# A change to a kernel

A Trainium2 kernel in Tile. Each change is traced through the code before it is run; then its result is given, and at the end why.

## The inputs

From the reference program:

~~~python
D_MODEL = 1024
BATCH = 1
SEQ = 256
DEPTH = 2
PLE_DIM = 256
HEAD_DIM = 64
DIFF_HEADS = 4
DIFF_QK = 2 * HEAD_DIM
DIFF_V = 2 * HEAD_DIM
FOX_HEADS = 4
FOX_DIM = HEAD_DIM
RET_HEADS = 4
RET_DIM = HEAD_DIM
WA = DIFF_HEADS * DIFF_V
WB = FOX_HEADS * FOX_DIM
WC = RET_HEADS * RET_DIM
MIX_WIDTH = WA + WB + WC
IN_SIZES = (DIFF_HEADS * DIFF_QK, DIFF_HEADS * DIFF_QK, WA, WB, WB, WB, FOX_HEADS, WC, WC, WC, WC)
IN_COLS = sum(IN_SIZES)
Q_BLOCK = 128
RET_CHUNK = 128
RET_THETA = 10000.0
D_FF_DENSE = 2816
N_EXPERTS = 8
TOP_K = 2
D_FF_EXPERT = 3584
N_DENSE = (DEPTH + 1) // 2
N_MOE = DEPTH // 2
EPS = 1e-6
NEG_INF = -1e30
kernel_name = "hymba_diff_fox_retnet_moe_trunk"
_drawn_inputs = setup_inputs
def setup_inputs(seed: int = 0) -> dict:
    key = jax.random.key(seed)
    ks = jax.random.split(key, 26)
    f32 = jnp.float32
    def nrm(k, shape, scale):
        return jax.random.normal(k, shape, f32) * scale
    def gain(k, shape):
        return 1.0 + 0.05 * jax.random.normal(k, shape, f32)
    return {
        "x": nrm(ks[0], (BATCH, SEQ, D_MODEL), 1.0),
        "p": nrm(ks[1], (DEPTH, BATCH, SEQ, PLE_DIM), 1.0),
        "norm_mix": gain(ks[2], (DEPTH, D_MODEL)),
        "w_in": nrm(ks[3], (DEPTH, D_MODEL, IN_COLS), D_MODEL ** -0.5),
        "b_forget": 3.0 + 0.5 * jax.random.normal(ks[4], (DEPTH, FOX_HEADS), f32),
        "lambda_q1": nrm(ks[5], (DEPTH, HEAD_DIM), 0.1),
        "lambda_k1": nrm(ks[6], (DEPTH, HEAD_DIM), 0.1),
        "lambda_q2": nrm(ks[7], (DEPTH, HEAD_DIM), 0.1),
        "lambda_k2": nrm(ks[8], (DEPTH, HEAD_DIM), 0.1),
        "diff_subln": gain(ks[9], (DEPTH, DIFF_V)),
        "ret_gn": gain(ks[10], (DEPTH, WC)),
        "w_out": nrm(ks[11], (DEPTH, MIX_WIDTH, D_MODEL), MIX_WIDTH ** -0.5),
        "norm_ffn": gain(ks[12], (DEPTH, D_MODEL)),
        "dense_w_gate": nrm(ks[13], (N_DENSE, D_MODEL, D_FF_DENSE), D_MODEL ** -0.5),
        "dense_w_up": nrm(ks[14], (N_DENSE, D_MODEL, D_FF_DENSE), D_MODEL ** -0.5),
        "dense_w_down": nrm(ks[15], (N_DENSE, D_FF_DENSE, D_MODEL), D_FF_DENSE ** -0.5),
        "router": nrm(ks[16], (N_MOE, D_MODEL, N_EXPERTS), D_MODEL ** -0.5),
        "moe_w_gate": nrm(ks[17], (N_MOE, N_EXPERTS, D_MODEL, D_FF_EXPERT), D_MODEL ** -0.5),
        "moe_w_up": nrm(ks[18], (N_MOE, N_EXPERTS, D_MODEL, D_FF_EXPERT), D_MODEL ** -0.5),
        "moe_w_down": nrm(ks[19], (N_MOE, N_EXPERTS, D_FF_EXPERT, D_MODEL), D_FF_EXPERT ** -0.5),
        "ple_norm": gain(ks[20], (DEPTH, D_MODEL)),
        "ple_gate": nrm(ks[21], (DEPTH, D_MODEL, D_MODEL), D_MODEL ** -0.5),
        "ple_proj": nrm(ks[22], (DEPTH, PLE_DIM, D_MODEL), PLE_DIM ** -0.5),
        "final_norm": gain(ks[23], (D_MODEL,)),
    }
def setup_inputs(seed=0):
    import zlib
    import numpy as np
    out = dict(_drawn_inputs(seed))
    spreads = {}
    factors = {'ple_norm': 4.411}
    for name, (base, spread) in spreads.items():
        noise = np.random.default_rng([zlib.crc32(name.encode()), seed]).standard_normal(out[name].shape)
        drawn = base * np.exp(spread * noise) if base else spread * noise
        out[name] = __import__('jax').numpy.asarray(drawn.astype(out[name].dtype))
    for name, factor in factors.items():
        out[name] = (out[name] * factor).astype(out[name].dtype)
    return out
~~~

## The kernel

This version passes the check below. Parts that the changes do not touch are left out, as marked.

~~~python
import math
from contextlib import ExitStack
import numpy as np
import concourse.bass as bass
import concourse.tile as tile
from concourse import mybir
from concourse.bass import ds
from concourse._compat import with_exitstack
FT = mybir.dt.float32
FR = mybir.dt.float32r
I32 = mybir.dt.int32
AF = mybir.ActivationFunctionType
OP = mybir.AluOpType
PSUM = bass.MemoryType.PSUM
D = 1024
S = 256
NT = 2
KD = D // 128
DEPTH = 2
PLE = 256
FD = 2816
FE = 3584
NE = 8
CAP = 128
EPS = 1e-6
NEG = -1e30
QA, KA, VA, QB, KB, VB, FB, QC, KC, VC, GC, END = 0, 512, 1024, 1536, 1792, 2048, 2304, 2308, 2564, 2820, 3076, 3332
_WIDTHS = [("ident", 128), ("mask", 384), ("tri", 128), ("cos", 256), ("sin", 256), ("decay", 4 * 256),
           ("slots", 128), ("below", 64), ("crow", 3), ("experts", 8)]
_AT = {}
# ... lines 31 to 34 left out
NCONST = _n
WMAX = 8 * 260
def _constants():
    c = np.zeros((128, NCONST), np.float32)
    def put(name, a):
        lo, hi = _AT[name]
        c[:, lo:hi] = np.asarray(a, np.float64).reshape(128, hi - lo)
# ... lines 42 to 53 left out
        for w, sc in ((0, 1.0), (1, 0.125)):
# ... lines 55 to 76 left out
def hymba_trunk(ctx: ExitStack, tc: tile.TileContext, A: dict, out: bass.AP, stop=None, cap=CAP, dump=None):
    nc = tc.nc
    V, G, ACT, PE = nc.vector, nc.gpsimd, nc.scalar, nc.tensor
    pool = lambda name, bufs=1, **k: ctx.enter_context(tc.tile_pool(name=name, bufs=bufs, **k))
    scoped = lambda name, bufs=1, side="left": tc.tile_pool(name=name, bufs=bufs, side=side, reuse_waits="tile")
    cp = pool("consts")
    small = pool("small", 4)
    psum = pool("psum", 4, space=PSUM)
    gp = pool("gains", 1)
    def mmtile():
        return psum.tile([128, 512], FT, name="mm", tag="mm")
    def aux():
        return psum.tile([128, 512], FT, name="aux", tag="aux")
    h = cp.tile([128, NT, D], FT, name="h")
    ident = cp.tile([128, 128], FT, name="ident")
    mhalf = cp.tile([128, 8], FT, name="mhalf")
    G.memset(mhalf, -0.5)
    ones = cp.tile([128, 128], FT, name="ones")
    G.memset(ones, 1.0)
    C = {}
    def load(t, src):
        nc.sync.dma_start(t, src)
        return t
    def const(name, p):
        lo, hi = _AT[name]
        C[name] = load(p.tile([128, hi - lo], FT, name="c_" + name), A["consts"][:, lo:hi])
        return C[name]
    def bcast(row, n, p, name, **k):
        return load(p.tile([128, n], FT, name=name, **k),
                    bass.AP(tensor=row.tensor, offset=row.offset, ap=[[0, 128], [1, n]]))
    load(h[:, 0], A["x"][0, :128, :])
    gain_0 = bcast(A["norm_mix"][0], D, gp, "gain")
    load(ident, A["consts"][:, _AT["ident"][0]:_AT["ident"][1]])
    load(h[:, 1], A["x"][0, 128:, :])
    work = pool("work", 1)
    class Ring:
        def __init__(self, p, raw, parts):
            self.p, self.raw, self.parts = p, raw, parts
            self.more, self.n = None, 0
        def widen(self, p, raw):
            self.more, self.extra, self.n = p, raw, 0
        def unit(self, src, nk, n):
            p, bufs = self.p, self.raw
            if self.more is not None:
                at, all_ = self.n % (self.raw + self.extra), self.raw + self.extra
                if (at + 1) * self.extra // all_ > at * self.extra // all_:
                    p, bufs = self.more, self.extra
                self.n += 1
            r = p.tile([128, WMAX], FT, name="raw", tag="raw", bufs=bufs)
            v = r[:, :nk * n].rearrange("p (k n) -> p k n", k=nk)
            load(v, src.rearrange("(k p) n -> p k n", p=128))
            hi = self.p.tile([128, WMAX], FR, name="whi", tag="whi", bufs=self.parts)
            lo = self.p.tile([128, WMAX], FR, name="wlo", tag="wlo", bufs=self.parts)
            hv = hi[:, :nk * n].rearrange("p (k n) -> p k n", k=nk)
            lv = lo[:, :nk * n].rearrange("p (k n) -> p k n", k=nk)
            for k in (slice(0, nk // 2), slice(nk // 2, nk)):
                ACT.copy(hv[:, k], v[:, k])
                V.tensor_tensor(lv[:, k], v[:, k], hv[:, k].bitcast(FT), op=OP.subtract)
            return hv, lv
    def mm(o, a, b, start, stop):
        PE.matmul(o, a, b, start=start, stop=stop, skip_group_check=True)
    def tok_mm(o, x, ks, unit, n0, n, t, start, stop):
        xh, xl = x
        wh, wl = unit
        r = slice(t * 128, (t + 1) * 128)
        for j, k in enumerate(ks):
            mm(o, xh[:, k, r], wh[:, j, n0:n0 + n], start and j == 0, False)
            mm(o, xl[:, k, r], wh[:, j, n0:n0 + n], False, False)
        for j, k in enumerate(ks):
            mm(o, xh[:, k, r], wl[:, j, n0:n0 + n], False, stop and j == len(ks) - 1)
    def col_mm(o, x, ks, unit, c0, start, stop):
        xh, xl = x
        wh, wl = unit
        c = slice(c0, c0 + 128)
        for j, k in enumerate(ks):
            mm(o, wh[:, j, c], xh[:, k, :], start and j == 0, False)
            mm(o, wh[:, j, c], xl[:, k, :], False, False)
        for j, k in enumerate(ks):
            mm(o, wl[:, j, c], xh[:, k, :], False, stop and j == len(ks) - 1)
    def split(hi, lo, src):
        ACT.copy(hi, src)
        V.tensor_tensor(lo, src, hi.bitcast(FT), op=OP.subtract)
    def rsqrt_mean(ss, n, scale=1.0):
        v = small.tile([128, 8], FT, name="rs_v")
        r = small.tile([128, 8], FT, name="rs_r")
        G.tensor_scalar(v[:, :n], ss, scale, EPS, op0=OP.mult, op1=OP.add)
        G.tensor_tensor(r[:, :n], v[:, :n], mhalf[:, :n], op=OP.pow)
        return r
    HALF = (slice(0, 512), slice(512, 1024))
    sums = {}
    def squares(t, n):
        if t not in sums:
            sums[t] = small.tile([128, 2], FT, name="rms_ss")
        sq = work.tile([128, 512], FT, name="sq")
        ACT.activation(sq, h[:, t, HALF[n]], AF.Square, accum_out=sums[t][:, n:n + 1])
    def add_h(t, n, a):
        V.tensor_tensor(h[:, t, HALF[n]], h[:, t, HALF[n]], a, op=OP.add)
        squares(t, n)
    def rms_rows(t, g, o, done=None):
        ss = sums.pop(t)
        tot = small.tile([128, 1], FT, name="rms_tot")
        G.tensor_tensor(tot, ss[:, 0:1], ss[:, 1:2], op=OP.add)
        r = rsqrt_mean(tot, 1, 1.0 / D)
        for n in range(2):
            V.scalar_tensor_tensor(o[:, HALF[n]], h[:, t, HALF[n]], r[:, :1], g[:, HALF[n]], op0=OP.mult, op1=OP.mult)
            if done:
                done(n)
    def turn(src, x, t, k0=0, n=4):
        ps = aux()
        for j in range(n):
            PE.transpose(ps[:, j * 128:(j + 1) * 128], src[:, j * 128:(j + 1) * 128], ident)
        v = ps[:, :n * 128].rearrange("p (k n) -> p k n", k=n)
        r = slice(t * 128, (t + 1) * 128)
        split(x[0][:, k0:k0 + n, r], x[1][:, k0:k0 + n, r], v)
    def gain(row):
        return bcast(row, D, gp, "gain")
    def new_x(p):
        xh = p.tile([128, KD, S], FR, name="xh", tag="xh")
        xl = p.tile([128, KD, S], FR, name="xl", tag="xl")
        return xh, xl
    def norm_turned(p, xnp, g):
        x = new_x(p)
        for t in range(NT):
            xn = xnp.tile([128, D], FT, name="xn", tag="xn")
            rms_rows(t, g, xn, lambda n: turn(xn[:, HALF[n]], x, t, 4 * n))
        return x
    for t in range(NT):
        for n in range(2):
            squares(t, n)
    def mixer(i, ring, xp, xnp, mp, wk):
        win = A["w_in"][i]
        g = gain_0 if i == 0 else gain(A["norm_mix"][i])
        x = norm_turned(xp, xnp, g)
        lam_init = 0.8 - 0.6 * math.exp(-0.3 * i)
        K = {}
        def tok_chunks(*chunks):
            work = []
            for c0, n, evict in chunks:
                if n > 260:
                    us = [(ring.unit(win[kk * 512:(kk + 1) * 512, c0:c0 + n], 4, n), range(4 * kk, 4 * kk + 4))
                          for kk in range(2)]
                else:
                    us = [(ring.unit(win[:, c0:c0 + n], 8, n), range(8))]
                work.append((n, evict, us))
                constants(c0)
            for t in range(NT):
                for n, evict, us in work:
                    ps = mmtile()
                    for j, (u, ks) in enumerate(us):
                        tok_mm(ps[:, :n], x, ks, u, 0, n, t, j == 0, j == len(us) - 1)
                    evict(t, ps)
        def constants(c0):
            if c0 == VB:
                if i == 0:
                    const("tri", cp)
                K["crow"] = const("crow", mp)
                K["cos"], K["sin"] = const("cos", mp), const("sin", mp)
            elif c0 == QC:
                K["mask"] = const("mask", mp)
                K["decay"] = const("decay", mp)
            elif c0 == VC:
                K["rgn"] = bcast(A["ret_gn"][i], 256, mp, "rgn")
                diff_lambda()
        def col_half(c0, o, half):
            u = ring.unit(win[:, c0 + half * 256:c0 + half * 256 + 256], 8, 256)
            for j in range(2):
                ps = mmtile()
                col_mm(ps[:, :S], x, range(8), u, j * 128, True, True)
                ACT.copy(o[:, 2 * half + j], ps[:, :S])
        otok = [xnp.tile([128, D], FT, name="xn", tag="xn") for t in range(NT)]
        def softmax_head(q, k, s, extra=None):
# ... lines 248 to 252 left out
            nz = wk.tile([128, 384], FT, name="nz")
            nm = small.tile([128, 2], FT, name="nm")
# ... lines 255 to 257 left out
            e = wk.tile([128, 384], FT, name="e", bufs=6)
# ... lines 259 to 262 left out
        def turn_w(w):
            ps = aux()
            for j in range(3):
                PE.transpose(ps[:, j * 128:(j + 1) * 128], w[:, j * 128:(j + 1) * 128], ident)
            wt = wk.tile([128, 384], FT, name="wt")
            ACT.copy(wt, ps[:, :384])
            return wt
        def av(o, wt, v, c0, n):
            c = slice(c0, c0 + n)
            mm(o[:, 0], wt[:, :128], v[:, 0, c], True, True)
            mm(o[:, 1], wt[:, 128:256], v[:, 0, c], True, False)
            mm(o[:, 1], wt[:, 256:], v[:, 1, c], False, True)
        va = mp.tile([128, NT, 512], FT, name="va")
        qa = mp.tile([128, 4, S], FT, name="qa")
        ka = mp.tile([128, 4, S], FT, name="ka")
        def diff_lambda():
            lq = mp.tile([128, 4, 64], FT, name="lq")
# ... lines 280 to 284 left out
            ls = small.tile([128, 2], FT, name="ls")
            le = small.tile([128, 2], FT, name="le")
            nlam = mp.tile([128, 1], FT, name="nlam")
            lj = wk.tile([128, 64], FT, name="lj", bufs=1)
# ... lines 289 to 294 left out
        def diff_scores(p):
            s = small.tile([128, 4], FT, name="ds")
# ... lines 297 to 308 left out
        def diff_out(p):
# ... lines 310 to 313 left out
            ss = small.tile([128, 2], FT, name="dss")
            for t in range(NT):
                sq = wk.tile([128, 128], FT, name="sq", bufs=1)
# ... lines 317 to 321 left out
        vb = mp.tile([128, NT, 256], FT, name="vb")
        fb = mp.tile([128, NT, 4], FT, name="fb")
        qkb = mp.tile([128, 4, S], FT, name="qkb")
        def vb_evict(t, ps):
            ACT.copy(vb[:, t], ps[:, :256])
            V.tensor_tensor(fb[:, t], ps[:, 256:260], bf, op=OP.add)
        def fox_rows():
            fz = small.tile([128, NT, 4], FT, name="fz", bufs=1)
            fe = small.tile([128, NT, 4], FT, name="fe", bufs=1)
# ... lines 331 to 336 left out
            sp = wk.tile([128, 2, NT, 4, 32], FT, name="rot_a", bufs=1)
# ... lines 338 to 342 left out
            for z in range(2):
# ... lines 344 to 349 left out
                rh = wk.tile([128, S], FR, name="row_h", bufs=1)
                row = mp.tile([128, S], FR, name=f"row{z}")
                ACT.copy(rh, ps[:, :S])
                rt = wk.tile([128, S], FT, name="row_t", bufs=1)
# ... lines 354 to 356 left out
        def fox_scores(hd):
            r = slice(64 * (hd % 2), 64 * (hd % 2) + 64)
            rr = slice(32 * hd, 32 * hd + 4)
            s = small.tile([128, 2], FT, name="fs", bufs=4)
            e = softmax_head(qkb[r, hd // 2], qkb[r, 2 + hd // 2], s, (K["row", 0][rr], K["row", 1][rr]))
            V.reciprocal(s, s)
            K["e", hd] = e, s
        def fox_out(hd):
            e, s = K.pop(("e", hd))
            wt = turn_w(e)
            ps = aux()
            o = ps[:, :128].rearrange("p (t n) -> p t n", t=NT)
            av(o, wt, vb, hd * 64, 64)
            for t in range(NT):
                V.tensor_scalar(otok[t][:, 512 + hd * 64:576 + hd * 64], o[:, t], s[:, t:t + 1], None, op0=OP.mult)
        qkc = mp.tile([128, 4, S], FT, name="qkc")
        vc = mp.tile([128, NT, 256], FT, name="vc")
        gc = mp.tile([128, NT, 256], FT, name="gc")
        oc = mp.tile([128, NT * 4, 64], FT, name="oc")
        def rotate(t, ps):
# ... lines 377 to 379 left out
            a = wk.tile([128, 2, 4, 64], FT, name="rot_a", bufs=1)
            b = wk.tile([128, 2, 4, 64], FT, name="rot_b", bufs=1)
# ... lines 382 to 393 left out
        def ret_scores(hd):
            dec = K["decay"].rearrange("p (h n) -> p h n", h=4)
            r = slice(64 * (hd % 2), 64 * (hd % 2) + 64)
            q, k = qkc[r, hd // 2], qkc[r, 2 + hd // 2]
            ps = aux()
            mm(ps[:, :256], k[:, :128], q, True, True)
            mm(ps[:, 256:384], k[:, 128:], q[:, 128:], True, True)
            at = wk.tile([128, 384], FT, name="at", bufs=4)
            V.tensor_tensor(at[:, :256], ps[:, :256], dec[:, hd], op=OP.mult)
            V.tensor_tensor(at[:, 256:], ps[:, 256:384], dec[:, hd, :128], op=OP.mult)
            K["at", hd] = at
        def ret_out():
# ... lines 406 to 410 left out
            mu = small.tile([128, 8], FT, name="mu", bufs=1)
# ... lines 412 to 414 left out
            sq = wk.tile([128, 2, 4, 64], FT, name="rot_b", bufs=1).rearrange("p w h d -> p (w h) d")
            ACT.activation(sq, oc, AF.Square)
            va8 = small.tile([128, 8], FT, name="va8", bufs=1)
# ... lines 418 to 423 left out
        def gc_evict(t, ps):
            ACT.activation(gc[:, t], ps[:, :256], AF.Silu)
# ... lines 426 to 458 left out
        for t in range(NT):
            V.tensor_tensor(otok[t][:, 768:], oc[:, 4 * t:4 * t + 4].rearrange("p g n -> p (g n)"), gc[:, t],
                            op=OP.mult)
        wout = A["w_out"][i]
        y = [[mmtile() for n in range(2)] for t in range(NT)]
        ox = new_x(xp)
        ks_ = (4, 6, 0, 2)
        for k in ks_:
            u = ring.unit(wout[k * 128:(k + 2) * 128, :], 2, D)
            for t in range(NT):
                turn(otok[t][:, k * 128:(k + 2) * 128], ox, t, k, 2)
                for n in range(2):
                    tok_mm(y[t][n], ox, range(k, k + 2), u, n * 512, 512, t, k == ks_[0], k == ks_[-1])
                    if k == ks_[-1]:
                        add_h(t, n, y[t][n])
    def ple_rows(i, ring, pp, wk):
        pt = wk.tile([128, NT, PLE], FT, name="ptok", bufs=1)
        for t in range(NT):
            load(pt[:, t], A["p"][i, 0, t * 128:(t + 1) * 128, :])
        px = (wk.tile([128, 2, S], FR, name="pxh", bufs=1), wk.tile([128, 2, S], FR, name="pxl", bufs=1))
        for t in range(NT):
            turn(pt[:, t], px, t, 0, 2)
        u = ring.unit(A["ple_proj"][i], 2, D)
        for t in range(NT):
            for n in range(2):
                ps = mmtile()
                tok_mm(ps, px, range(2), u, n * 512, 512, t, True, True)
                ACT.copy(pp[:, t, n * 512:(n + 1) * 512], ps)
    def ple(i, ring, xp, xnp, pp, wk):
        g = gain(A["ple_norm"][i])
        x = norm_turned(xp, xnp, g)
        w = A["ple_gate"][i]
        for n in range(2):
            us = [ring.unit(w[kk * 512:(kk + 1) * 512, n * 512:(n + 1) * 512], 4, 512) for kk in range(2)]
            for t in range(NT):
                ps = mmtile()
                for kk in range(2):
                    tok_mm(ps, x, range(4 * kk, 4 * kk + 4), us[kk], 0, 512, t, kk == 0, kk == 1)
                c = slice(n * 512, (n + 1) * 512)
                sg = wk.tile([128, 512], FT, name="ple_sg")
                ACT.activation(sg, ps, AF.Sigmoid)
                V.tensor_tensor(sg, sg, pp[:, t, c], op=OP.mult)
                add_h(t, n, sg)
    def dense(ring, xp, xnp, fp, between):
        g = gain(A["norm_ffn"][0])
        x = norm_turned(xp, xnp, g)
        wg, wu, wd = A["dense_w_gate"][0], A["dense_w_up"][0], A["dense_w_down"][0]
        y = [[aux() for n in range(2)] for t in range(NT)]
        NF = FD // 256
        prev = None
        def down(f, hx):
            u = ring.unit(wd[f * 256:(f + 1) * 256, :], 2, D)
            for t in range(NT):
                for n in range(2):
                    tok_mm(y[t][n], hx, range(2), u, n * 512, 512, t, f == 0, f == NF - 1)
                    if f == NF - 1:
                        add_h(t, n, y[t][n])
        for f in range(NF):
# ... lines 517 to 519 left out
            hx = (fp.tile([128, 2, S], FR, name="hh"), fp.tile([128, 2, S], FR, name="hl"))
            if f == 0:
                for t in range(NT):
                    for z in range(2):
                        tok_mm(ps[t][:, z * 256:(z + 1) * 256], x, range(8), us[z], 0, 256, t, True, True)
            else:
                for z in range(2):
                    for j in range(2):
                        col_mm(ps[j][:, z * 256:(z + 1) * 256], x, range(8), us[z], j * 128, True, True)
            for j in range(2):
                sg = fp.tile([128, S], FT, name="sg")
                ACT.activation(sg, ps[j][:, :256], AF.Silu)
                V.tensor_tensor(sg, sg, ps[j][:, 256:], op=OP.mult)
                if f == 0:
                    turn(sg, hx, j, 0, 2)
                else:
                    split(hx[0][:, j], hx[1][:, j], sg)
            if f > 0:
                down(f - 1, prev)
            prev = hx
        down(NF - 1, prev)
        between()
    def moe(ring, ep, between):
        g = gain(A["norm_ffn"][1])
        xrow = ep.tile([128, NT, D], FT, name="xrow", bufs=1)
        rt = ep.tile([128, KD, NE], FT, name="router", bufs=1)
        load(rt, A["router"][0].rearrange("(k p) e -> p k e", p=128))
        slots = const("slots", ep)
        below = const("below", ep).rearrange("p (e j) -> p e j", e=NE)
        lg = ep.tile([128, NT, NE], FT, name="lg", bufs=1)
        rank = ep.tile([128, NT, NE], FT, name="rank", bufs=1)
        sel = ep.tile([128, NT, NE], FT, name="sel", bufs=1)
        gate = ep.tile([128, NT, NE], FT, name="gate", bufs=1)
        slot = ep.tile([128, NT, NE], FT, name="slot", bufs=1)
        s1 = ep.tile([128, 4], FT, name="s1", bufs=1)
        for t in range(NT):
            xn = xrow[:, t]
            xt = ep.tile([128, KD, 128], FT, name="xt_e", tag=("yxh", "yxl")[t], bufs=1)
            def turned(n):
                ps = aux()
                for j in range(4):
                    PE.transpose(ps[:, j * 128:(j + 1) * 128], xn[:, (4 * n + j) * 128:(4 * n + j + 1) * 128], ident)
                ACT.copy(xt[:, 4 * n:4 * n + 4], ps.rearrange("p (k n) -> p k n", k=4))
            rms_rows(t, g, xn, turned)
            ps = aux()
            for k in range(KD):
                mm(ps[:, :NE], xt[:, k], rt[:, k], k == 0, k == KD - 1)
            l = lg[:, t]
            V.tensor_copy(l, ps[:, :NE])
            cmp = ep.tile([128, 2, NE, NE], FT, name="cmp", bufs=2)
            lj = l[:, None, :].to_broadcast([128, NE, NE])
            li = l[:, :, None].to_broadcast([128, NE, NE])
            V.tensor_tensor(cmp[:, 0], lj, li, op=OP.is_gt)
            V.tensor_tensor(cmp[:, 1], lj, li, op=OP.is_equal)
            V.tensor_tensor(cmp[:, 1], cmp[:, 1], below, op=OP.mult)
            V.tensor_tensor(cmp[:, 0], cmp[:, 0], cmp[:, 1], op=OP.add)
            V.tensor_reduce(rank[:, t], cmp[:, 0], axis=mybir.AxisListType.X, op=OP.add)
            V.tensor_scalar(sel[:, t], rank[:, t], 2.0, None, op0=OP.is_lt)
            V.tensor_reduce(s1[:, t:t + 1], l, axis=mybir.AxisListType.X, op=OP.max, negate=True)
            ex = ep.tile([128, NE], FT, name="ex", bufs=2)
            ACT.activation(ex, l, AF.Exp, bias=s1[:, t:t + 1])
            V.scalar_tensor_tensor(ex, ex, 1.0, sel[:, t], op0=OP.mult, op1=OP.mult, accum_out=s1[:, 2 + t:3 + t])
            V.reciprocal(s1[:, 2 + t:3 + t], s1[:, 2 + t:3 + t])
            V.tensor_scalar(gate[:, t], ex, s1[:, 2 + t:3 + t], None, op0=OP.mult)
        between()
        ps = aux()
        tri = C["tri"]
        mm(ps[:, :NE], tri, sel[:, 0], True, True)
        mm(ps[:, NE:2 * NE], ones[:, :128], sel[:, 0], True, False)
        mm(ps[:, NE:2 * NE], tri, sel[:, 1], False, True)
        mm(ps[:, 2 * NE:3 * NE], ones[:, :128], sel[:, 0], True, False)
        mm(ps[:, 2 * NE:3 * NE], ones[:, :128], sel[:, 1], False, True)
        for t in range(NT):
            V.tensor_tensor(slot[:, t], sel[:, t], ps[:, t * NE:(t + 1) * NE], op=OP.mult)
        V.tensor_scalar(slot, slot, -1.0, None, op0=OP.add)
        cmax = ep.tile([128, 1], FT, name="cmax", bufs=1)
        cmax_i = ep.tile([1, 1], I32, name="cmax_i", bufs=1)
        V.tensor_reduce(cmax, ps[:, 2 * NE:3 * NE], axis=mybir.AxisListType.X, op=OP.max)
        V.tensor_copy(cmax_i, cmax[0:1])
        wg, wu, wd = A["moe_w_gate"][0], A["moe_w_up"][0], A["moe_w_down"][0]
        NF = FE // 512
        def rows(w, e, r0, n, c):
            if isinstance(e, int):
                return w[e, r0:r0 + n, c]
            return w[ds(e, 1), r0:r0 + n, c].rearrange("o r c -> (o r) c")
        def prepare(col, n):
            pe = ep.tile([128, NT, 128], FT, name="pe")
            for t in range(NT):
                if n < 128:
                    V.memset(pe[:, t, n:], 0.0)
                V.tensor_scalar(pe[:, t, :n], slots[:, :n], col(t), None, op0=OP.is_equal)
            xg = (ep.tile([128, KD, 128], FR, name="xgh"), ep.tile([128, KD, 128], FR, name="xgl"))
            for k0 in (0, 4):
                ps = aux()
                for j in range(4):
                    k = k0 + j
                    for t in range(NT):
                        mm(ps[:, j * 128:(j + 1) * 128], xrow[:, t, k * 128:(k + 1) * 128], pe[:, t],
                           t == 0, t == NT - 1)
                split(xg[0][:, k0:k0 + 4], xg[1][:, k0:k0 + 4], ps.rearrange("p (k n) -> p k n", k=4))
            ps = aux()
            for t in range(NT):
                PE.transpose(ps[:, t * 128:(t + 1) * 128], pe[:, t], ident)
            pt = ep.tile([128, NT, 128], FR, name="pt")
            ACT.copy(pt, ps[:, :256].rearrange("p (t n) -> p t n", t=NT))
            return xg, pt
        def gate_up(e, f, xg):
            c = slice(f * 512, (f + 1) * 512)
            ps = []
            for w in (wg, wu):
                p1 = mmtile()
                for kk in range(2):
                    u = ring.unit(rows(w, e, kk * 512, 512, c), 4, 512)
                    tok_mm(p1, xg, range(4 * kk, 4 * kk + 4), u, 0, 512, 0, kk == 0, kk == 1)
                ps.append(p1)
            sg = ep.tile([128, 512], FT, name="sg")
            ACT.activation(sg, ps[0], AF.Silu)
            V.tensor_tensor(sg, sg, ps[1], op=OP.mult)
            return sg
        def down(e, f, sg, y):
            hx = (ep.tile([128, 4, 128], FR, name="hxh"), ep.tile([128, 4, 128], FR, name="hxl"))
            turn(sg, hx, 0, 0)
            for kk in range(2):
                u = ring.unit(rows(wd, e, f * 512 + kk * 256, 256, slice(0, D)), 2, D)
                for n in range(2):
                    tok_mm(y[n], (hx[0][:, 2 * kk:2 * kk + 2], hx[1][:, 2 * kk:2 * kk + 2]), range(2), u, n * 512,
                           512, 0, f == 0 and kk == 0, f == NF - 1 and kk == 1)
        def scatter(y, pt, gcol):
            yx = (ep.tile([128, D], FR, name="yxh", tag="yxh", bufs=1), ep.tile([128, D], FR, name="yxl", tag="yxl", bufs=1))
            for n in range(2):
                c = slice(n * 512, (n + 1) * 512)
                split(yx[0][:, c], yx[1][:, c], y[n])
            for t in range(NT):
                for n in range(2):
                    c = slice(n * 512, (n + 1) * 512)
                    ps = aux()
                    for z in range(2):
                        mm(ps, pt[:, t], yx[z][:, c], z == 0, z == 1)
                    V.scalar_tensor_tensor(h[:, t, c], ps, gcol(t), h[:, t, c], op0=OP.mult, op1=OP.add)
        class Job:
            def __init__(self, e, col, n, gcol):
                self.e, self.col, self.n, self.gcol = e, col, n, gcol
                self.y = None
            def prepare(self):
                self.xg, self.pt = prepare(self.col, self.n)
            def down(self, f, sg):
                if f == 0:
                    self.y = [aux() for n in range(2)]
                down(self.e, f, sg, self.y)
                if f == NF - 1:
                    scatter(self.y, self.pt, self.gcol)
        def run(jobs):
            jobs[0].prepare()
            pend = None
            for n, job in enumerate(jobs):
                for f in range(NF):
                    sg = gate_up(job.e, f, job.xg)
                    if pend is not None:
                        pend[0].down(*pend[1:])
                    pend = (job, f, sg)
                    if f == NF - 3 and n + 1 < len(jobs):
                        jobs[n + 1].prepare()
            pend[0].down(*pend[1:])
        run([Job(e, lambda t, e=e: slot[:, t, e:e + 1], cap, lambda t, e=e: gate[:, t, e:e + 1]) for e in range(NE)])
        experts = const("experts", ep)
        ei = ep.tile([128, 1], FT, name="ei", bufs=1)
        hot = ep.tile([128, NE], FT, name="hot", bufs=1)
        se = ep.tile([128, NT, 2], FT, name="se", bufs=1)
        V.memset(ei, 0.0)
        n_max = nc.values_load(cmax_i[0:1, 0:1], min_val=0, max_val=S)
        with tc.If(n_max > cap):
            with tc.For_i(0, NE, 1) as e:
                V.tensor_scalar(hot, experts, ei, None, op0=OP.is_equal)
                V.tensor_scalar(ei, ei, 1.0, None, op0=OP.add)
                for t in range(NT):
                    for z, src in ((0, slot), (1, gate)):
                        hj = ep.tile([128, NE], FT, name="hj", bufs=2)
                        V.scalar_tensor_tensor(hj, hot, 1.0, src[:, t], op0=OP.mult, op1=OP.mult,
                                               accum_out=se[:, t, z:z + 1])
                for s0 in range(cap, S, 128):
                    sc = ep.tile([128, NT], FT, name="sc", bufs=2)
                    V.tensor_scalar(sc, se[:, :, 0], float(-s0), None, op0=OP.add)
                    run([Job(e, lambda t: sc[:, t:t + 1], min(128, S - s0), lambda t: se[:, t, 1:2])])
    def store():
        for t in range(NT):
            nc.sync.dma_start(out[0, t * 128:(t + 1) * 128, :], h[:, t])
    ring = Ring(pool("ring"), 4, 3)
    with scoped("xt", 2, "right") as xp, scoped("xn", 2, "right") as xnp:
        for i in range(DEPTH):
            with scoped(f"mix{i}") as mp, scoped(f"mixw{i}", 2) as wk:
                mixer(i, ring, xp, xnp, mp, wk)
            if stop == f"mix{i}":
                return store()
            if i == 0:
                with scoped("ffn", 2) as fp, scoped("ple0") as pl:
                    pp = pl.tile([128, NT, D], FT, name="pp")
                    dense(ring, xp, xnp, fp, lambda: ple_rows(0, ring, pp, fp))
                    if stop == "ffn0":
                        return store()
                    ple(0, ring, xp, xnp, pp, fp)
                    if stop == "ple0":
                        return store()
    with scoped("ringB") as rp, scoped("ple1") as pl:
        ring.widen(rp, 5)
        pp = pl.tile([128, NT, D], FT, name="pp")
        with scoped("moe", 2, "right") as ep:
            moe(ring, ep, lambda: ple_rows(1, ring, pp, ep))
        if stop == "moe":
            return store()
        with scoped("xt1", 1, "right") as xp, scoped("xn1", 2, "right") as xnp:
            for t in range(NT):
                for n in range(2):
                    squares(t, n)
            ple(1, ring, xp, xnp, pp, xnp)
            g = gain(A["final_norm"])
            for t in range(NT):
                o = xnp.tile([128, D], FT, name="xn", tag="xn")
                rms_rows(t, g, o, lambda n: nc.sync.dma_start(out[0, t * 128:(t + 1) * 128, HALF[n]], o[:, HALF[n]]))
_INS = ['x', 'p', 'norm_mix', 'w_in', 'b_forget', 'lambda_q1', 'lambda_k1', 'lambda_q2', 'lambda_k2', 'diff_subln',
        'ret_gn', 'w_out', 'norm_ffn', 'dense_w_gate', 'dense_w_up', 'dense_w_down', 'router', 'moe_w_gate',
        'moe_w_up', 'moe_w_down', 'ple_norm', 'ple_gate', 'ple_proj', 'final_norm']
_OUTS = [((1, S, D), 'float32')]
def kernel(**inputs):
    import concourse.bacc as _bacc
    from concourse.bass_utils import run_bass_kernel_spmd as _run
    nc = _bacc.Bacc("TRN2", target_bir_lowering=False, num_devices=1)
    arrays, aps = {}, {}
    for name in _INS + ["consts"]:
        a = _constants() if name == "consts" else np.ascontiguousarray(inputs[name])
        arrays[f"in_{name}_dram"] = a
        aps[name] = nc.dram_tensor(f"in_{name}_dram", a.shape, mybir.dt.from_np(a.dtype), kind="ExternalInput").ap()
    shape, dtype = _OUTS[0]
    o = nc.dram_tensor("out_0_dram", shape, mybir.dt.from_np(np.dtype(dtype)), kind="ExternalOutput").ap()
# ... lines 753 to 757 left out
~~~

## The check

Each version is built for the chip and then run in the instruction-level simulator with its race detector on. The run must end, and the outputs must be finite and agree with the reference within bounds. A version can fail by a data race, a semaphore race, a deadlock, NaN or inf, wrong values, a read of memory that it has not written, or a refusal by the build. The simulator fills memory that was never written with NaN and refuses most reads of bytes that still belong to an earlier tile. Tile gives a tile its slot at its first write; tiles of one tag take their slots in the order in which the code first writes them, while other ready work may be reordered; a deadlock over slots is found when the kernel is built.

## Change 1, to the kernel above

~~~diff
--- before.py
+++ after.py
@@ -104,10 +104,17 @@
     def bcast(row, n, p, name, **k):
         return load(p.tile([128, n], FT, name=name, **k),
                     bass.AP(tensor=row.tensor, offset=row.offset, ap=[[0, 128], [1, n]]))
-    load(h[:, 0], A["x"][0, :128, :])
-    gain_0 = bcast(A["norm_mix"][0], D, gp, "gain")
+    HALF = (slice(0, 512), slice(512, 1024))
+    def load_x(t):
+        for n in range(2):
+            load(h[:, t, HALF[n]], A["x"][0, t * 128:(t + 1) * 128, HALF[n]])
+    g_row = gp.tile([128, D], FT, name="gain")
+    load(g_row[0:1], A["norm_mix"][0:1])
+    load_x(0)
     load(ident, A["consts"][:, _AT["ident"][0]:_AT["ident"][1]])
-    load(h[:, 1], A["x"][0, 128:, :])
+    gain_0 = [aux() for n in range(2)]
+    for n in range(2):
+        PE.matmul(gain_0[n], ones[0:1], g_row[0:1, HALF[n]], start=True, stop=True)
     work = pool("work", 1)
     class Ring:
         def __init__(self, p, raw, parts):
@@ -115,7 +122,7 @@
             self.more, self.n = None, 0
         def widen(self, p, raw):
             self.more, self.extra, self.n = p, raw, 0
-        def unit(self, src, nk, n):
+        def fetch(self, src, nk, n, pieces=1):
             p, bufs = self.p, self.raw
             if self.more is not None:
                 at, all_ = self.n % (self.raw + self.extra), self.raw + self.extra
@@ -124,7 +131,13 @@
                 self.n += 1
             r = p.tile([128, WMAX], FT, name="raw", tag="raw", bufs=bufs)
             v = r[:, :nk * n].rearrange("p (k n) -> p k n", k=nk)
-            load(v, src.rearrange("(k p) n -> p k n", p=128))
+            w = src.rearrange("(k p) n -> p k n", p=128)
+            for j in range(pieces):
+                k = slice(j * nk // pieces, (j + 1) * nk // pieces)
+                load(v[:, k], w[:, k])
+            return v, nk, n
+        def unit(self, src, nk, n):
+            v, nk, n = self.fetch(src, nk, n) if not isinstance(src, tuple) else src
             hi = self.p.tile([128, WMAX], FR, name="whi", tag="whi", bufs=self.parts)
             lo = self.p.tile([128, WMAX], FR, name="wlo", tag="wlo", bufs=self.parts)
             hv = hi[:, :nk * n].rearrange("p (k n) -> p k n", k=nk)
@@ -162,7 +175,6 @@
         G.tensor_scalar(v[:, :n], ss, scale, EPS, op0=OP.mult, op1=OP.add)
         G.tensor_tensor(r[:, :n], v[:, :n], mhalf[:, :n], op=OP.pow)
         return r
-    HALF = (slice(0, 512), slice(512, 1024))
     sums = {}
     def squares(t, n):
         if t not in sums:
@@ -178,9 +190,11 @@
         G.tensor_tensor(tot, ss[:, 0:1], ss[:, 1:2], op=OP.add)
         r = rsqrt_mean(tot, 1, 1.0 / D)
         for n in range(2):
-            V.scalar_tensor_tensor(o[:, HALF[n]], h[:, t, HALF[n]], r[:, :1], g[:, HALF[n]], op0=OP.mult, op1=OP.mult)
+            gn = g[n] if isinstance(g, list) else g[:, HALF[n]]
+            V.scalar_tensor_tensor(o[:, HALF[n]], h[:, t, HALF[n]], r[:, :1], gn, op0=OP.mult, op1=OP.mult)
             if done:
                 done(n)
+        return r
     def turn(src, x, t, k0=0, n=4):
         ps = aux()
         for j in range(n):
@@ -200,10 +214,7 @@
             xn = xnp.tile([128, D], FT, name="xn", tag="xn")
             rms_rows(t, g, xn, lambda n: turn(xn[:, HALF[n]], x, t, 4 * n))
         return x
-    for t in range(NT):
-        for n in range(2):
-            squares(t, n)
-    def mixer(i, ring, xp, xnp, mp, wk):
+    def mixer(i, ring, xp, xnp, mp, wk, first=None, after=None):
         win = A["w_in"][i]
         g = gain_0 if i == 0 else gain(A["norm_mix"][i])
         x = norm_turned(xp, xnp, g)
@@ -216,7 +227,8 @@
                     us = [(ring.unit(win[kk * 512:(kk + 1) * 512, c0:c0 + n], 4, n), range(4 * kk, 4 * kk + 4))
                           for kk in range(2)]
                 else:
-                    us = [(ring.unit(win[:, c0:c0 + n], 8, n), range(8))]
+                    src = first if first is not None and c0 == VB else win[:, c0:c0 + n]
+                    us = [(ring.unit(src, 8, n), range(8))]
                 work.append((n, evict, us))
                 constants(c0)
             for t in range(NT):
@@ -471,6 +483,8 @@
                     tok_mm(y[t][n], ox, range(k, k + 2), u, n * 512, 512, t, k == ks_[0], k == ks_[-1])
                     if k == ks_[-1]:
                         add_h(t, n, y[t][n])
+                        if after:
+                            after(t, n)
     def ple_rows(i, ring, pp, wk):
         pt = wk.tile([128, NT, PLE], FT, name="ptok", bufs=1)
         for t in range(NT):
@@ -540,10 +554,8 @@
         down(NF - 1, prev)
         between()
     def moe(ring, ep, between):
-        g = gain(A["norm_ffn"][1])
+        g = gain_1
         xrow = ep.tile([128, NT, D], FT, name="xrow", bufs=1)
-        rt = ep.tile([128, KD, NE], FT, name="router", bufs=1)
-        load(rt, A["router"][0].rearrange("(k p) e -> p k e", p=128))
         slots = const("slots", ep)
         below = const("below", ep).rearrange("p (e j) -> p e j", e=NE)
         lg = ep.tile([128, NT, NE], FT, name="lg", bufs=1)
@@ -553,19 +565,12 @@
         slot = ep.tile([128, NT, NE], FT, name="slot", bufs=1)
         s1 = ep.tile([128, 4], FT, name="s1", bufs=1)
         for t in range(NT):
-            xn = xrow[:, t]
-            xt = ep.tile([128, KD, 128], FT, name="xt_e", tag=("yxh", "yxl")[t], bufs=1)
-            def turned(n):
-                ps = aux()
-                for j in range(4):
-                    PE.transpose(ps[:, j * 128:(j + 1) * 128], xn[:, (4 * n + j) * 128:(4 * n + j + 1) * 128], ident)
-                ACT.copy(xt[:, 4 * n:4 * n + 4], ps.rearrange("p (k n) -> p k n", k=4))
-            rms_rows(t, g, xn, turned)
             ps = aux()
             for k in range(KD):
-                mm(ps[:, :NE], xt[:, k], rt[:, k], k == 0, k == KD - 1)
+                mm(ps[:, :NE], hT[:, k, t * 128:(t + 1) * 128], rg[:, k], k == 0, k == KD - 1)
+            r = rms_rows(t, g, xrow[:, t])
             l = lg[:, t]
-            V.tensor_copy(l, ps[:, :NE])
+            V.tensor_scalar(l, ps[:, :NE], r[:, :1], None, op0=OP.mult)
             cmp = ep.tile([128, 2, NE, NE], FT, name="cmp", bufs=2)
             lj = l[:, None, :].to_broadcast([128, NE, NE])
             li = l[:, :, None].to_broadcast([128, NE, NE])
@@ -581,7 +586,6 @@
             V.scalar_tensor_tensor(ex, ex, 1.0, sel[:, t], op0=OP.mult, op1=OP.mult, accum_out=s1[:, 2 + t:3 + t])
             V.reciprocal(s1[:, 2 + t:3 + t], s1[:, 2 + t:3 + t])
             V.tensor_scalar(gate[:, t], ex, s1[:, 2 + t:3 + t], None, op0=OP.mult)
-        between()
         ps = aux()
         tri = C["tri"]
         mm(ps[:, :NE], tri, sel[:, 0], True, True)
@@ -639,12 +643,13 @@
         def down(e, f, sg, y):
             hx = (ep.tile([128, 4, 128], FR, name="hxh"), ep.tile([128, 4, 128], FR, name="hxl"))
             turn(sg, hx, 0, 0)
-            for kk in range(2):
-                u = ring.unit(rows(wd, e, f * 512 + kk * 256, 256, slice(0, D)), 2, D)
-                for n in range(2):
-                    tok_mm(y[n], (hx[0][:, 2 * kk:2 * kk + 2], hx[1][:, 2 * kk:2 * kk + 2]), range(2), u, n * 512,
-                           512, 0, f == 0 and kk == 0, f == NF - 1 and kk == 1)
-        def scatter(y, pt, gcol):
+            us = [None, None]
+            for kk, n in ((0, 0), (0, 1), (1, 0), (1, 1)) if f < NF - 1 else ((0, 0), (1, 0), (0, 1), (1, 1)):
+                if us[kk] is None:
+                    us[kk] = ring.unit(rows(wd, e, f * 512 + kk * 256, 256, slice(0, D)), 2, D)
+                tok_mm(y[n], (hx[0][:, 2 * kk:2 * kk + 2], hx[1][:, 2 * kk:2 * kk + 2]), range(2), us[kk], n * 512,
+                       512, 0, f == 0 and kk == 0, f == NF - 1 and kk == 1)
+        def scatter(y, pt, gcol, last):
             yx = (ep.tile([128, D], FR, name="yxh", tag="yxh", bufs=1), ep.tile([128, D], FR, name="yxl", tag="yxl", bufs=1))
             for n in range(2):
                 c = slice(n * 512, (n + 1) * 512)
@@ -656,9 +661,12 @@
                     for z in range(2):
                         mm(ps, pt[:, t], yx[z][:, c], z == 0, z == 1)
                     V.scalar_tensor_tensor(h[:, t, c], ps, gcol(t), h[:, t, c], op0=OP.mult, op1=OP.add)
+                    if last:
+                        squares(t, n)
+        between()
         class Job:
-            def __init__(self, e, col, n, gcol):
-                self.e, self.col, self.n, self.gcol = e, col, n, gcol
+            def __init__(self, e, col, n, gcol, last=False):
+                self.e, self.col, self.n, self.gcol, self.last = e, col, n, gcol, last
                 self.y = None
             def prepare(self):
                 self.xg, self.pt = prepare(self.col, self.n)
@@ -667,12 +675,20 @@
                     self.y = [aux() for n in range(2)]
                 down(self.e, f, sg, self.y)
                 if f == NF - 1:
-                    scatter(self.y, self.pt, self.gcol)
-        def run(jobs):
+                    scatter(self.y, self.pt, self.gcol, self.last)
+        def run_alone(job):
+            job.prepare()
+            for f in range(NF):
+                job.down(f, gate_up(job.e, f, job.xg))
+        def run(jobs, at, overflow):
             jobs[0].prepare()
             pend = None
             for n, job in enumerate(jobs):
                 for f in range(NF):
+                    if f == 0 and n == at:
+                        pend[0].down(*pend[1:])
+                        pend = None
+                        overflow()
                     sg = gate_up(job.e, f, job.xg)
                     if pend is not None:
                         pend[0].down(*pend[1:])
@@ -680,34 +696,63 @@
                     if f == NF - 3 and n + 1 < len(jobs):
                         jobs[n + 1].prepare()
             pend[0].down(*pend[1:])
-        run([Job(e, lambda t, e=e: slot[:, t, e:e + 1], cap, lambda t, e=e: gate[:, t, e:e + 1]) for e in range(NE)])
         experts = const("experts", ep)
         ei = ep.tile([128, 1], FT, name="ei", bufs=1)
         hot = ep.tile([128, NE], FT, name="hot", bufs=1)
         se = ep.tile([128, NT, 2], FT, name="se", bufs=1)
-        V.memset(ei, 0.0)
-        n_max = nc.values_load(cmax_i[0:1, 0:1], min_val=0, max_val=S)
-        with tc.If(n_max > cap):
-            with tc.For_i(0, NE, 1) as e:
-                V.tensor_scalar(hot, experts, ei, None, op0=OP.is_equal)
-                V.tensor_scalar(ei, ei, 1.0, None, op0=OP.add)
-                for t in range(NT):
-                    for z, src in ((0, slot), (1, gate)):
-                        hj = ep.tile([128, NE], FT, name="hj", bufs=2)
-                        V.scalar_tensor_tensor(hj, hot, 1.0, src[:, t], op0=OP.mult, op1=OP.mult,
-                                               accum_out=se[:, t, z:z + 1])
-                for s0 in range(cap, S, 128):
-                    sc = ep.tile([128, NT], FT, name="sc", bufs=2)
-                    V.tensor_scalar(sc, se[:, :, 0], float(-s0), None, op0=OP.add)
-                    run([Job(e, lambda t: sc[:, t:t + 1], min(128, S - s0), lambda t: se[:, t, 1:2])])
+        def overflow():
+            V.memset(ei, 0.0)
+            n_max = nc.values_load(cmax_i[0:1, 0:1], min_val=0, max_val=S)
+            with tc.If(n_max > cap):
+                with tc.For_i(0, NE, 1) as e:
+                    V.tensor_scalar(hot, experts, ei, None, op0=OP.is_equal)
+                    V.tensor_scalar(ei, ei, 1.0, None, op0=OP.add)
+                    for t in range(NT):
+                        for z, src in ((0, slot), (1, gate)):
+                            hj = ep.tile([128, NE], FT, name="hj", bufs=2)
+                            V.scalar_tensor_tensor(hj, hot, 1.0, src[:, t], op0=OP.mult, op1=OP.mult,
+                                                   accum_out=se[:, t, z:z + 1])
+                    for s0 in range(cap, S, 128):
+                        sc = ep.tile([128, NT], FT, name="sc", bufs=2)
+                        V.tensor_scalar(sc, se[:, :, 0], float(-s0), None, op0=OP.add)
+                        run_alone(Job(e, lambda t: sc[:, t:t + 1], min(128, S - s0), lambda t: se[:, t, 1:2]))
+        run([Job(e, lambda t, e=e: slot[:, t, e:e + 1], cap, lambda t, e=e: gate[:, t, e:e + 1], e == NE - 1)
+             for e in range(NE)], NE // 2, overflow)
     def store():
         for t in range(NT):
             nc.sync.dma_start(out[0, t * 128:(t + 1) * 128, :], h[:, t])
     ring = Ring(pool("ring"), 4, 3)
+    first = ring.fetch(A["w_in"][0][:, VB:VB + 260], 8, 260, 2)
+    load_x(1)
+    for t in range(NT):
+        for n in range(2):
+            squares(t, n)
+    hT = rg = gain_1 = None
+    def scaled_router():
+        g = gain(A["norm_ffn"][1])
+        rt = load(cp.tile([128, KD, NE], FT, name="router"), A["router"][0].rearrange("(k p) e -> p k e", p=128))
+        ps = aux()
+        for k in range(KD):
+            PE.matmul(ps[:, k:k + 1], g[0:1, k * 128:(k + 1) * 128], ones[0:1, 0:1], start=True, stop=True,
+                      skip_group_check=True)
+        V.tensor_tensor(rt, rt, ps[:, :KD, None].to_broadcast([128, KD, NE]), op=OP.mult)
+        return g, rt
+    def turn_h(t, n):
+        ps = aux()
+        for j in range(4):
+            k = 4 * n + j
+            PE.transpose(ps[:, j * 128:(j + 1) * 128], h[:, t, k * 128:(k + 1) * 128], ident)
+        ACT.copy(hT[:, 4 * n:4 * n + 4, t * 128:(t + 1) * 128], ps.rearrange("p (k n) -> p k n", k=4))
     with scoped("xt", 2, "right") as xp, scoped("xn", 2, "right") as xnp:
         for i in range(DEPTH):
             with scoped(f"mix{i}") as mp, scoped(f"mixw{i}", 2) as wk:
-                mixer(i, ring, xp, xnp, mp, wk)
+                def after(t, n):
+                    nonlocal hT, rg, gain_1
+                    if hT is None:
+                        hT = xp.tile([128, KD, S], FT, name="hT", tag="xh")
+                        gain_1, rg = scaled_router()
+                    turn_h(t, n)
+                mixer(i, ring, xp, xnp, mp, wk, first if i == 0 else None, after if i == DEPTH - 1 else None)
             if stop == f"mix{i}":
                 return store()
             if i == 0:
@@ -727,9 +772,6 @@
         if stop == "moe":
             return store()
         with scoped("xt1", 1, "right") as xp, scoped("xn1", 2, "right") as xnp:
-            for t in range(NT):
-                for n in range(2):
-                    squares(t, n)
             ple(1, ring, xp, xnp, pp, xnp)
             g = gain(A["final_norm"])
             for t in range(NT):
~~~

### Trace

1. The diff, hunk by hunk.
   - `HALF` moves up. `load_x` loads `h` in half rows. `g_row` (tag gain, pool gp) receives one row. `gain_0` becomes two `aux` banks filled by K=1 matmuls.
   - `Ring.fetch` is split from `unit`, with `pieces`; it uses tag raw.
   - `rms_rows` accepts a list gain and returns `r`.
   - The first `squares` calls move after the ring. `mixer` gains `first` and `after`.
   - `moe` takes `gain_1`, drops the local router and `xt_e`, reads `hT` and `rg`, and scales logits by `r`.
   - `between()` moves below `scatter`. `down` reorders its last group. `scatter` calls `squares` for the last job.
   - `run_alone` is new, and `overflow` runs before job 4.
   - `scaled_router`, `turn_h` and `after` are new. The tile `hT` comes from `xp` under tag `xh`. The late `squares` loop is removed.

2. Gain by matmul. `load(g_row[0:1], A["norm_mix"][0:1])` writes partition 0 only, and the matmul reads `g_row[0:1, HALF[n]]`, the same partition. `ones[0:1]` is [1, 128], written whole by `G.memset(ones, 1.0)`. The output is 128 partitions by 512 fp32 = 2048 bytes, one bank, with `start=True`. Every row equals the gain. `V.scalar_tensor_tensor` then reads `h` in SBUF, `r` as scalar and `gn` in PSUM, so one tensor input is in PSUM, which the Trainium skill's PSUM page allows.

3. Do two held aux banks starve `turn`? PSUM has 4 mm and 4 aux banks. `gain_0` holds two until `norm_turned` for t=1, n=1. Each `turn` needs one of the other two and frees it after `split`. The two banks suffice.

4. Prefetched unit. `fetch(..., 8, 260, 2)` writes k 0..3 and then 4..7, all of `v`, 2080 columns = `WMAX`. `unit` unpacks the tuple at `c0 == VB`, where n is 260 and takes the else branch. The chunk order is in left-out lines. If other chunks come first, three raw slots remain for them, enough to keep turning. `self.more` is None then, so the count is untouched.

5. First sums. `load_x(0)` and `load_x(1)` together write all of `h` before the four `squares` calls. `HALF[0]` and `HALF[1]` fill columns 0 and 1 of each `rms_ss`. `mixer` pops both.

6. Scaled router. For k = 0, 3, 7 the matmul takes `g[0:1, k*128:(k+1)*128]` as the stationary operand and a 1x1 one, so `ps[p, k] = g[k*128+p]`. The router layout is `(k p) e -> p k e`, which agrees. Each `start=True` clears bits only, and no column is accumulated again, so earlier columns keep their values. Logits are r · Σ h·g·router, algebraically the former value. `rt` lives in `cp` and stays open. `gain_1` lives in `gp`, and no other `gain` call stands between it and the use in `moe`.

7. Writing `hT`. `after(0, 0)` allocates it. Tag `xh` has two slots: `x` of mixer 1 and `ox`. The third takes the slot of `x`, whose last reader is a projection before the output product. FT and FR have equal bytes, 8 x 256 x 4 = 8192. Calls (0,0), (0,1), (1,0), (1,1) write k 0..3 and 4..7 for each token half, so all bytes are written. `add_h` precedes each call, so `h` is final for mixer 1.

8. Who owns those bytes at the read? The reader is in `moe`: `mm(ps[:, :NE], hT[:, k, t * 128:(t + 1) * 128], rg[:, k], ...)`. The owner is `xp` from `with scoped("xt", 2, "right") as xp`. That block encloses only the `for i in range(DEPTH)` loop. The next statement at its own level is `with scoped("ringB")`, and `moe` is called inside it, in `with scoped("moe", 2, "right") as ep`. The pool of `hT` is therefore closed before `moe` starts, and `ep` opens on the same right side.

9. Do new tiles reach that range? `xp` covered 2 x 8192 for `xh` and 2 x 8192 for `xl`, at the right edge. `ep` starts from that edge: `xrow` 8192, `slots` 512, `xgh` and `xgl` 2 x 4096 each, `hxh`, `hxl`, `yxh`, `yxl`, `sg`, `pe`, `pt`. Its total far exceeds 32768 bytes, so the 8192 of `hT` lie under tiles of `ep`. In code order `const("slots", ep)` and `const("below", ep)` are written before the first `hT` read, and `rms_rows(t, g, xrow[:, t])` for t=0 is written before the t=1 read. Which slot `hT` had, and the placement inside a pool, are not printed.

10. Does a wait save it? `reuse_waits="tile"` makes a new tile wait on the old tile's release. If that release counted accesses traced after the close, `xrow` would wait for the t=1 matmuls, which need only `hT`, `rg` and another aux bank, and no cycle would form. If the release belongs to the close of the pool, nothing protects the later reads, and the bytes pass to the tiles of `ep`. No printed line extends the life of `hT` past its `with`. This stays open as the serious fault.

11. `down` at f = 6: order (0,0), (1,0), (0,1), (1,1). Both units are live, two of three `whi` slots. Each `y[n]` gets kk 0 and then 1, with stop on kk 1. The sums are unchanged.

12. `overflow` before job 4. The pending down of job 3, f=6 runs first, then `pend = None`. Job 4 was prepared at f = 4 of job 3 and holds one `xgh`, `xgl` and `pt` slot. `run_alone` needs the other, freed by job 3's last `gate_up` and its scatter. Job 5 then takes that slot, given allocation from the free slots. `cmax_i` was written earlier. `h` receives additions in another order only.

13. Removed late `squares`. Job 7 has `last=True`, and its `scatter` calls `squares(t, n)` after each `h` update, four calls. `moe` popped the former sums, so new ones are created, and `ple(1)` pops them. The overflow part now precedes them, so no `h` update is missed.

14. `between()` now follows the slot computation and precedes job 0. `pp` is written before `ple(1)`, and `C["tri"]` is read from `cp`. This place is sound.

15. Forecast. The arithmetic, banks and job order hold up. The one use not covered is `hT`, read in `moe` after its pool closed while `ep` tiles take the same right-side bytes. The expected first failure is a read of bytes that belong to another tile. The alternative is that the per-tile release follows the late readers, and then the version passes.

Verdict before the run: it reads memory that it has not written, or goes out of bounds (chance of passing: 36 in 100).

### Result

The version passed the check.

## Why change 1 passed

A near version deadlocked:

~~~text
DeadlockException: Deadlock detected!
Tile gain_14351 (needed by I-14352, InstDMACopy from kernel.py::98) is waiting for a slot of tag 'gain' (without tag= or offset=, a tile's tag is its name) of pool 'gains' (bufs=1); all of that tag's slots are held by gain_14143.
Tile sg_9387 (needed by I-9248, BassTileConditionalBlock from kernel.py::704) is waiting for a slot of tag 'sg' (without tag= or offset=, a tile's tag is its name) of pool 'moe' (bufs=2); only 1 of that tag's slots is held (by sg_9159), but this control-flow block can't start until as many are free as its body uses.
[cut]
~~~

From that version to this one:

~~~diff
--- before.py
+++ after.py
@@ -686,10 +686,12 @@
             for n, job in enumerate(jobs):
                 for f in range(NF):
+                    if f == 0 and n == at:
+                        pend[0].down(*pend[1:])
+                        pend = None
+                        overflow()
                     sg = gate_up(job.e, f, job.xg)
                     if pend is not None:
                         pend[0].down(*pend[1:])
                     pend = (job, f, sg)
-                    if f == 0 and n == at:
-                        overflow()
                     if f == NF - 3 and n + 1 < len(jobs):
                         jobs[n + 1].prepare()
~~~

The easiest place to break is the call of `overflow()` in the middle of the job pipeline. `overflow` contains `with tc.If(n_max > cap)`, whose body runs `gate_up` and so uses the tag `sg` of pool `moe`, with two slots. By the message, such a block cannot start until as many slots are free as its body uses.

The near version called `overflow()` after `pend = (job, f, sg)`. The `sg` of job 4, f = 0 was then live, and its reader, `pend[0].down(*pend[1:])`, came only after the block. The message shows this: `sg_9387` waits, one slot is held by `sg_9159`, and the conditional block cannot start. The `gain_14351` line is likely a consequence: the readers that free `gain_14143` likely stand behind the block.

This version runs `pend[0].down(*pend[1:])` and `pend = None` before `overflow()`, and only then calls `gate_up` for job 4. No `sg` crosses the block. Job 4, prepared earlier, keeps one slot each of `xgh`, `xgl` and `pt`. `run_alone` prepares one job, since `range(cap, S, 128)` makes one trip, and job 3's last `gate_up` and its scatter have freed the other slots. Job 4's `y` is not yet allocated.

The deciding rule comes from the message.

On a chip. No chip run of this version is shown, and a pass in the simulator leaves that open.

The trace in hindsight. Steps 10 and 15 went wrong. Step 8 is right that the pool closes before `moe`, and step 9 that tiles of `ep` are written before late reads of `hT`, but neither makes a fault by itself. Step 10 said that no printed line extends the life of `hT` past its `with`. The printed `scoped` passes `reuse_waits="tile"`, and Tile makes each release depend on all accessors of the tile, which likely includes those traced in `moe`. New tiles in that range then likely wait for the `hT` reads. Step 10 had this reading, found no cycle, and still let step 15 forecast a read of bytes that belong to another tile. The pass agrees with the waiting reading, but does not print which bytes `hT` shared. The passing version does not show the fault named.

Step 12 reached the right place and quoted `pend = None`, but counted only `xgh`, `xgl` and `pt`. It never counted `sg`, the tag that the near version exhausts, nor asked what the conditional block needs free at its start.

To carry over. When a conditional block is moved into a software pipeline, list every tile still awaiting a reader behind the block and count, per tag whose tiles the block's body writes first, as `sg` here, whether as many slots are left free as the body uses, at most all of the tag's slots. For a tile read after its pool's `with` has ended, check whether its release follows its accessors before calling it overwritten.
